# A change to a kernel

A Trainium2 kernel in Tile. Each change is traced through the code before it is run; then its result is given, and at the end why.

## The inputs

From the reference program:

~~~python
D_MODEL = 1024
BATCH = 1
SEQ = 512
DEPTH = 1
DEC_BATCH = 8
DEC_SEQ = 8
PAST_LEN = 4096
PAGE_SIZE = 128
SSM_INNER = D_MODEL
SSM_HEAD_DIM = 64
SSM_HEADS = SSM_INNER // SSM_HEAD_DIM
SSM_GROUPS = 2
SSM_STATE = 128
SSM_CONV = 4
SSM_CHUNK = 64
SSM_CONV_DIM = SSM_INNER + 2 * SSM_GROUPS * SSM_STATE
ML_HEADS = 4
ML_V_DIM = D_MODEL // ML_HEADS
ML_QK_DIM = ML_V_DIM // 2
ML_INNER = ML_HEADS * ML_V_DIM
ML_QK_WIDTH = ML_HEADS * ML_QK_DIM
ML_CHUNK = 64
MIX_WIDTH = SSM_INNER + ML_INNER
IN_WIDTH = SSM_INNER + SSM_CONV_DIM + SSM_HEADS + 2 * ML_QK_WIDTH + ML_INNER + 2 * ML_HEADS + ML_INNER
N_MEM = 256
X_HEADS = 4
X_HEAD_DIM = D_MODEL // X_HEADS
X_WIDTH = X_HEADS * X_HEAD_DIM
FFN_HIDDEN = ((8 * D_MODEL + 3 * 256 - 1) // (3 * 256)) * 256
EPS = 1e-6
kernel_name = 'hymba_ssd_mlstm_memxattn_step'
~~~

The reference program's inputs, by name, type and shape:

~~~text
x_prompt: float32 [1, 512, 1024]
x_sample: float32 [8, 8, 1024]
mem_prompt: float32 [1, 256, 1024]
state_ssm: float32 [1, 8, 16, 64, 128]
state_conv: float32 [1, 8, 3, 1536]
state_mlstm_c: float32 [1, 8, 4, 128, 256]
state_mlstm_n: float32 [1, 8, 4, 128]
state_mlstm_m: float32 [1, 8, 4]
cache_mem_k: float32 [1, 8, 256, 4, 256]
cache_mem_v: float32 [1, 8, 256, 4, 256]
g_pre_mix: float32 [1, 1024]
w_in: float32 [1, 1024, 5656]
conv_w: float32 [1, 4, 1536]
conv_b: float32 [1, 1536]
dt_bias: float32 [1, 16]
a_log: float32 [1, 16]
d_skip: float32 [1, 16]
g_ssm_out: float32 [1, 1024]
b_igate: float32 [1, 4]
b_fgate: float32 [1, 4]
g_mlstm_out: float32 [1, 1024]
w_out: float32 [1, 2048, 1024]
g_post_mix: float32 [1, 1024]
g_mem: float32 [1, 1024]
w_mem_k: float32 [1, 1024, 1024]
w_mem_v: float32 [1, 1024, 1024]
g_pre_x: float32 [1, 1024]
w_xq: float32 [1, 1024, 1024]
w_xo: float32 [1, 1024, 1024]
g_post_x: float32 [1, 1024]
g_pre_ffn: float32 [1, 1024]
w_gate: float32 [1, 1024, 2816]
w_up: float32 [1, 1024, 2816]
w_down: float32 [1, 2816, 1024]
g_post_ffn: float32 [1, 1024]
~~~

## The kernel

This version passes the check below. Parts that the changes do not touch are left out, as marked.

~~~python
from contextlib import ExitStack
import ml_dtypes
import numpy as np
import concourse.bacc as bacc
import concourse.bass as bass
import concourse.tile as tile
from concourse import mybir
from concourse.bass_utils import run_bass_kernel_spmd
F32 = mybir.dt.float32
F32R = mybir.dt.float32r
BF16 = mybir.dt.bfloat16
AF = mybir.ActivationFunctionType
ALU = mybir.AluOpType
AX = mybir.AxisListType
PSUM = bass.MemoryType.PSUM
P = 128
T = 576
# ... lines 18 to 20 left out
KT = 8
# ... lines 22 to 94 left out
def build(nc, tc, ctx, I, O):
    V, A, G, S, TE = nc.vector, nc.scalar, nc.gpsimd, nc.sync, nc.tensor
    mm = TE.matmul
    cp = ctx.enter_context(tc.tile_pool(name="const", bufs=1))
    wp = ctx.enter_context(tc.tile_pool(name="weights", bufs=1))
    big = ctx.enter_context(tc.tile_pool(name="big", bufs=1))
# ... lines 101 to 106 left out
    def SL(slot, name, dt=F32, shape=(P, KT, T)):
        return big.tile(list(shape), dt, name=name, tag="s%d" % slot, bufs=1)
# ... lines 109 to 134 left out
            raw = wp.tile([P, 1024], F32, name="raw", tag="raw", bufs=2)
# ... lines 136 to 139 left out
        hi, lo = [(pool or wp).tile([P, 1024], F32R, name=k, tag=k, bufs=NWX if pool else 3) for k in ("whi", "wlo")]
# ... lines 141 to 148 left out
    def split(hi, lo, src, eng=None):
        A.copy(hi, src)
        (eng or V).tensor_tensor(lo, src, hi.bitcast(F32), op=ALU.subtract)
# ... lines 152 to 169 left out
    pows, ssq_mm, rops, rows = [], [], [], []
    def rstd_cols(ssq, chunks, name, d=1024.0, alloc=None):
# ... lines 172 to 186 left out
        V.tensor_tensor(a, y, y, op=ALU.mult)
        V.scalar_tensor_tensor(a, a, -0.5, v, op0=ALU.mult, op1=ALU.mult)
        rops.append(V.scalar_tensor_tensor(r, a, 1.5, y, op0=ALU.add, op1=ALU.mult))
# ... lines 190 to 202 left out
        s = pool.tile([P, w], F32, name=name, tag="ssq", bufs=2)
        return s
    def add_sq(pool, ssq, src, j, w=T, eng=None, t0=0, q=None):
# ... lines 206 to 209 left out
                q = pool.tile([P, T if w > 320 else 320], F32, name="sq", tag="sq", bufs=2)
# ... lines 211 to 218 left out
    ml = stv.enter_context(tc.tile_pool(name="ml", bufs=1, reuse_waits="tile"))
# ... lines 220 to 241 left out
    wi = [[wp.tile([P, 1024], F32R, name=k, tag=k, bufs=3) for k in ("whi", "wlo")] for _ in range(2)]
    raws = [wp.tile([P, 1024], F32, name="raw", tag="raw", bufs=2) for _ in range(2)]
# ... lines 244 to 269 left out
    st = ExitStack()
    sp = st.enter_context(tc.tile_pool(name="startp", bufs=1, reuse_waits="tile"))
    ssqx = sp.tile([P, 640], F32, name="ssqx")
    G.memset(ssqx[:, T:640], 1.0)
    with tc.high_priority(offset=300), tc.issue_after(uhk.ins), tc.issue_after(ulk.ins):
# ... lines 275 to 279 left out
    with tc.issue_after(stop.ins), tc.high_priority(offset=300):
# ... lines 281 to 287 left out
    with tc.issue_after(last[0].ins), tc.issue_after(last[1].ins):
        w3 = split_w(I["win"][4], cut=1024)
    ps0.append([BP("ps_in")[:, :256], None])
    stop = gemm(ps0[3][0], [(*w3, KT)], U, UL, 0, 256)
    with tc.issue_after(stop.ins), tc.high_priority(offset=300):
        rstd_rows(rx, CHUNKS, rxb)
    st.close()
    def in_tile(i, evac, cut=CUT):
        if i < 5:
            for (t0, n), ps in zip(HALVES, ps0[i - 1]):
                if ps is None:
# ... lines 299 to 302 left out
        else:
            with tc.issue_after(pows[0].ins), tc.issue_after(rops[0].ins):
                w = split_w(I["win"][i], cut=cut, acc=True)
# ... lines 306 to 310 left out
    bcp = stb.enter_context(tc.tile_pool(name="bcp", bufs=1, reuse_waits="tile"))
# ... lines 312 to 314 left out
    gp_ = stgp.enter_context(tc.tile_pool(name="gates", bufs=1, reuse_waits="tile"))
# ... lines 316 to 321 left out
    def gate_tile():
        with tc.issue_after(rops[0].ins):
            hi, lo = split_w(I["win"][0], cut=1024)
        h3, l3 = [w.rearrange("p (k c) -> p k c", c=P) for w in (hi, lo)]
        V.tensor_copy(h3[:, :, 64:104], l3[:, :, 0:40])
        for t0, n in HALVES:
            ps = GP("ps_in")[:, :n]
            for k in range(KT):
                mm(ps[0:104, :], h3[:, k, 0:104], U(k, t0, n), start=k == 0, stop=k == KT - 1, skip_group_check=True)
                mm(ps[0:40, :], h3[:, k, 0:40], UL(k, t0, n), start=False, stop=k == KT - 1, skip_group_check=True)
# ... lines 332 to 335 left out
            A.activation(xc, xc, AF.Identity, bias=gb[0:40, :], scale=C32("sgn")[0:40, :])
    st = ExitStack()
    cv = st.enter_context(tc.tile_pool(name="conv", bufs=1, reuse_waits="tile"))
    convo = cv.tile([P, 12, 27], F32, name="convo")
    cst = cv.tile([P, 12, NB, 3], F32, name="cst")
    S.dma_start(cst, I["convst"])
    def conv_tile(j, dst):
# ... lines 343 to 356 left out
        A.activation(ac[:, 0:600], cb[:, 0:600], AF.Identity, scale=PAR("convw", 4 * j), bias=PAR("convb", j))
# ... lines 358 to 363 left out
    qk = SL(1, "qk")
# ... lines 365 to 375 left out
    st.close()
# ... lines 377 to 379 left out
    S.dma_start(rmask, I["rmask"])
# ... lines 381 to 385 left out
    A.activation(e1, e1, AF.Exp, scale=-1.0)
    pl = row("pl", 36)
    V.tensor_scalar(pl, e1, L1P[9], None, op0=ALU.mult)
    for k in range(8, -1, -1):
        V.scalar_tensor_tensor(pl, pl, L1P[k], e1, op0=ALU.add, op1=ALU.mult)
    V.scalar_tensor_tensor(pl, x36, 0.0, pl, op0=ALU.max, op1=ALU.add)
# ... lines 392 to 394 left out
    V.tensor_tensor_scan(cum, rmask, la, 0.0, op0=ALU.mult, op1=ALU.add)
    r4 = slice(32, 36)
    r1 = row("r1", 100)
    with tc.issue_after(pows[0].ins):
        G.memset(r1, 0.0)
    A.copy(r1[0:16, :], cum[0:16, :])
    A.copy(r1[32:48, :], pl[0:16, :])
    i2, mrw, mp = row("i2"), row("mrw", tag="xg"), row("mp", tag="pl")
    l2, gpr = row("l2", tag="e1"), row("gpr", tag="rmask")
    G.tensor_copy(l2[r4, :], la[r4, :])
    G.memset(l2[r4, TP:T:8], NEG)
# ... lines 406 to 409 left out
    V.tensor_tensor_scan(mrw[r4, :], l2[r4, :], i2[r4, :], 0.0, op0=ALU.add, op1=ALU.max)
# ... lines 411 to 415 left out
    V.tensor_tensor(sx[r4, :], cum[r4, :], mrw[r4, :], op=ALU.subtract)
    V.tensor_tensor(sx[r4, :], sx[r4, :], mp[r4, :], op=ALU.add)
    V.tensor_tensor(gpr[r4, :], ig[r4, :], cum[r4, :], op=ALU.subtract)
    V.tensor_tensor(gpr[r4, :], gpr[r4, :], mp[r4, :], op=ALU.subtract)
    r2 = row("r2", 4, tag="i2")
    A.copy(r1[64:68, :], gpr[r4, :])
    A.copy(r1[96:100, :], sx[r4, :])
    A.copy(r2, mrw[r4, :])
    V.tensor_copy(cdup, cum[0:16, TP:T].unsqueeze(1).to_broadcast([16, 2, TS]))
    A.copy(mrow, r2[:, TP:T])
    btt, d1t = row("btt", 48, BF16, tag="ig"), row("d1t", 48, tag="e1")
    for st_, src, n in ((cumst, cum[0:16, :], 16), (sxst, sx[r4, :], 4)):
# ... lines 428 to 432 left out
        V.tensor_tensor(d1, src, bt, op=ALU.subtract)
        V.tensor_copy(bt, d1)
        A.copy(st_[32:32 + n, :], bt)
        V.tensor_tensor(d1, d1, bt, op=ALU.subtract)
        A.copy(st_[64:64 + n, :], d1)
    with tc.high_priority(offset=1000):
        psc = MP("ps_ct")
        for c in range(4):
            TE.transpose(psc[:, c * 104:c * 104 + 100], r1[:, c * P:(c + 1) * P], ident[0:100, 0:100])
            TE.transpose(psc[:, c * 104 + 100:c * 104 + 104], r2[:, c * P:(c + 1) * P], ident[0:4, 0:4])
        A.copy(CT[:, 0:4, :], psc[:, 0:416].rearrange("p (c k) -> p c k", c=4))
        psc = MP("ps_ct2")
        TE.transpose(psc[:TS, 0:100], r1[:, TP:T], ident[0:100, 0:100])
        TE.transpose(psc[:TS, 100:104], r2[:, TP:T], ident[0:4, 0:4])
# ... lines 447 to 450 left out
        V.tensor_tensor(wend[:, 0:4, :], en[:, :, 0:16], CT[:, 0:4, 0:16], op=ALU.subtract)
# ... lines 452 to 456 left out
        V.tensor_tensor(wend[:TS, 4, :], pse[:TS, 0:16], CT[:TS, 4, 0:16], op=ALU.subtract)
# ... lines 458 to 462 left out
        A.activation(expnm, CT[:, 0:4, 100:104], AF.Exp, scale=-1.0)
        V.tensor_scalar(ncum, CT[:, 0:4, 0:16], -1.0, None, op0=ALU.mult)
    S.dma_start(O["mo"][:, 0:1], r2[:, 511:512])
    S.dma_start(O["mo"][:, 1:9], r2[:, 519:576:8])
    stgp.close()
    y = xs
    st = ExitStack()
    sd = st.enter_context(tc.tile_pool(name="ssd", bufs=1, reuse_waits="tile"))
    maskp4 = C16("maskp").unsqueeze(1).to_broadcast([P, 4, P])
    def ssd_prompt(g):
# ... lines 473 to 485 left out
        for c in range(4):
# ... lines 487 to 492 left out
            xdt.append(xd)
# ... lines 494 to 504 left out
            hs.append(h)
        S.dma_start(O["ssmp"][:, g * 512:(g + 1) * 512], hs[4].rearrange("p h k -> p (h k)"))
        for j in range(4):
# ... lines 508 to 510 left out
            for k in range(2):
# ... lines 512 to 520 left out
                lms.append(lm)
# ... lines 522 to 540 left out
    def stacks(pool, a, b, hb, nb=1):
# ... lines 542 to 547 left out
        V.tensor_tensor(sa_[l, :], a[r, :], sa_[r, :].bitcast(F32), op=ALU.subtract)
        A.copy(sb_[r, :], b[r, :])
        V.tensor_tensor(sb_[o, :], b[r, :], sb_[r, :].bitcast(F32), op=ALU.subtract)
# ... lines 551 to 553 left out
    sd = st2.enter_context(tc.tile_pool(name="ssds", bufs=1, side="right", reuse_waits="tile"))
# ... lines 555 to 579 left out
    for g in range(2):
# ... lines 581 to 587 left out
        V.tensor_tensor(lm, pb3[:TS], CT[:TS, 4, 8 * g:8 * g + 8].unsqueeze(2).to_broadcast([TS, 8, TS]), op=ALU.subtract)
        G.tensor_tensor(lm, lm, masks8, op=ALU.add)
# ... lines 590 to 607 left out
    for b in range(4):
        hns = [sd.tile([P, 16, 64], F32, name="h0", tag="t4", bufs=3) for _ in range(2)]
        for hb in range(2):
            S.dma_start(hns[hb], I["h0"][4 * hb + b])
# ... lines 612 to 617 left out
        for hb in range(2):
            bb, hn, (bst, xst) = 4 * hb + b, hns[hb], hbs[hb]
            bm = sd.tile([96, 256], F32R, name="bm", tag="bm", bufs=1)
            A.activation(bm, bst.bitcast(F32), AF.Copy, scale=C32("bmask")[:96, b:b + 1])
# ... lines 622 to 637 left out
    st.close()
    stb.close()
    zp = stv.enter_context(tc.tile_pool(name="zp", bufs=1, reuse_waits="tile"))
    for j in range(1, 8):
        qk_tile(j)
    vt4 = SL(2, "vt4", F32, (P, 4, 4, 258))
# ... lines 644 to 669 left out
    def v_evac(h):
        def ev(c, ps):
            if c < 4:
                for i in range(2):
                    A.activation(vt4[:, c + i, h, 0:256], ps[:, 256 * i:256 * i + 256], AF.Copy, scale=rx[:, c + i:c + i + 1])
            else:
                A.copy(vts[:TS, h, 0:256], ps[TS:P, 0:256])
                V.tensor_tensor(vts[:TS, h, 0:256], vts[:TS, h, 0:256], ps[:TS, 0:256], op=ALU.add)
                A.activation(vts[:TS, h, 0:256], vts[:TS, h, 0:256], AF.Copy, scale=rx[:TS, 4:5])
        return ev
    for h in range(4):
        gemm_tok(I["wv"][h], U, UL, CHUNKS, v_evac(h), True)
    st = ExitStack()
    mp_ = st.enter_context(tc.tile_pool(name="mlp", bufs=1, reuse_waits="tile"))
# ... lines 684 to 691 left out
        V.tensor_tensor(d, d, ex, op=ALU.max)
# ... lines 693 to 696 left out
        V.tensor_tensor(v, d, d, op=ALU.mult)
        V.tensor_tensor(v, v, ss, op=ALU.mult)
        V.tensor_scalar(v, v, 1.0 / 256.0, EPS, op0=ALU.mult, op1=ALU.add)
        G.tensor_tensor(yy, v, C32("nhalf")[:, :n4], op=ALU.pow)
        V.tensor_tensor(a, yy, yy, op=ALU.mult)
        V.scalar_tensor_tensor(a, a, -0.5, v, op0=ALU.mult, op1=ALU.mult)
        V.scalar_tensor_tensor(a, a, 1.5, yy, op0=ALU.add, op1=ALU.mult)
        V.tensor_tensor(a, a, d, op=ALU.mult)
# ... lines 705 to 721 left out
        V.tensor_tensor(dm, dm, pss, op=ALU.mult)
# ... lines 723 to 754 left out
    ms = st2.enter_context(tc.tile_pool(name="mls", bufs=1, side="right", reuse_waits="tile"))
# ... lines 756 to 765 left out
    G.tensor_tensor(ds_, ds_, masks4, op=ALU.add)
# ... lines 767 to 782 left out
    for hb in range(2):
# ... lines 784 to 789 left out
        for b in range(4):
            bb = 4 * hb + b
            c0 = ms.tile([P, 4, 258], F32, name="c0", tag="t4", bufs=3)
            S.dma_start(c0, I["c0"][bb])
# ... lines 794 to 797 left out
            A.activation(km, kst.bitcast(F32), AF.Copy, scale=C32("bmask")[:96, b:b + 1])
# ... lines 799 to 813 left out
        A.activation(ex, psx[:, 0:1], AF.Exp, scale=-1.0)
# ... lines 815 to 822 left out
    st.close()
    def tmp():
        return ml.tile([P, 512], F32, name="tmp", tag="tmp", bufs=2)
    def z_evac(j):
        def ev(t0, n, ps):
            t = tmp()[:, 0:n]
            V.tensor_tensor(ps, ps, rxb[:, t0:t0 + n], op=ALU.mult)
            A.activation(t, ps, AF.Tanh, scale=0.5)
            V.scalar_tensor_tensor(t, t, 1.0, ps, op0=ALU.add, op1=ALU.mult)
            yj = y[:, j, t0:t0 + n]
            V.scalar_tensor_tensor(yj, t, 0.5, yj, op0=ALU.mult, op1=ALU.mult)
            add_sq(None, ssqg[j // 4], yj, j % 4, n, t0=t0, q=t)
        return ev
    ssqg = [zp.tile([P, 640], F32, name="ssqg%d" % g) for g in range(2)]
    for g in range(2):
        G.memset(ssqg[g][:, T:640], 1.0)
    for j in range(8):
        in_tile(21 + j, z_evac(j))
    big0 = ctx.enter_context(tc.tile_pool(name="big0", bufs=1, side="right", reuse_waits="tile"))
    def SL0(name, dt=F32R):
        return big0.tile([P, KT, T], dt, name=name, tag="s0", bufs=1)
    wk = ExitStack()
    wq = wk.enter_context(tc.tile_pool(name="wq", bufs=1, side="right", reuse_waits="tile"))
    mixs_h = SL0("mixs_h")
    mixs_l = SL(2, "mixs_l", F32R)
    gn_rc = {}
    def gn_stats(g):
        gn_rc[g] = ssqg[g], rstd_cols([ssqg[g]], CHUNKS, "rg%d" % g, 512.0, GP)
    def gn_apply(g):
        rb, rc = gn_rc[g]
        rb = rb[:, 0:T]
# ... lines 854 to 867 stand in the diff
    mixm_l = SL(4, "mixm_l", F32R)
    ogs = ml.tile([P, KT, TS], F32, name="ogs")
    def og_evac(j):
        def ev(t0, n, ps):
            t = tmp()[:, 0:n]
            V.tensor_tensor(t, ps, rxb[:, t0:t0 + n], op=ALU.mult)
            A.activation(t, t, AF.Tanh, scale=0.5)
            hm = qk[:, 4 * (j % 2) + j // 2, t0:t0 + 256]
            V.scalar_tensor_tensor(hm, t[:, 0:256], 1.0, hm, op0=ALU.add, op1=ALU.mult)
            if t0:
                G.tensor_copy(ogs[:, j, :], t[:, 256:320])
        return ev
    GN = {0: lambda: gn_stats(0), 1: lambda: gn_stats(1), 2: lambda: gn_apply(0), 4: lambda: gn_apply(1)}
# ... lines 881 to 889 left out
    ph = ctx.enter_context(tc.tile_pool(name="rows", bufs=1, reuse_waits="tile"))
    spb.close()
    pn.append(ctx.enter_context(tc.tile_pool(name="pn", bufs=1, space=PSUM, reuse_waits="tile")))
    def ssq_tile(name):
        ssq = ph.tile([P, 640], F32, name=name, tag="ssq", bufs=2)
# ... lines 895 to 905 left out
    def pre_parts(i, x, h_, l_, gain, js=range(8)):
        t0, n = HALVES[i]
        c = slice(t0, t0 + n)
        for j in js:
            A.activation(h_[:, j, c], x[:, j, c], AF.Copy, scale=PAR(gain, j))
            V.scalar_tensor_tensor(l_[:, j, c], x[:, j, c], PAR(gain, j), h_[:, j, c].bitcast(F32),
                                   op0=ALU.mult, op1=ALU.subtract)
    def pre_sums(i, x, ssq, js=range(8)):
        t0, n = HALVES[i]
        for j in js:
            add_sq(ph, ssq, x[:, j, t0:t0 + n], j, n, t0=t0)
# ... lines 917 to 919 left out
        rstd_rows(rc, HCHUNKS[i], rb, B1)
        return rc
    def rb_tile(name):
        return ph.tile([P, T], F32, name=name, tag="rb", bufs=2)
    recent = {}
    def weights(key, src, n=1024, pool=None, cut=CUT, acc=False):
        for kept in recent.values():
            for k, w in kept:
                if k == key:
                    return w
        kept = recent.setdefault(pool, [])
        kept.append((key, split_w(src, n, cut, acc, pool)))
# ... lines 932 to 938 stand in the diff
           ("u", 5)]
    pre = dr.tile([P, len(PRE), 1024], F32, name="pre")
    evs, ahead = [], []
    def presplit(n):
        while ahead:
            n_, c, t_ = ahead.pop(0)
            h_ = at.tile([P, 1024], F32R, name="preh", tag="prh", bufs=1)
            with tc.issue_after(evs[-1].ins):
                A.copy(h_[:, c], t_[:, c])
            V.tensor_tensor(t_[:, c], t_[:, c], h_[:, c].bitcast(F32), op=ALU.subtract)
            G.dma_start(pre[:, n_, c], t_[:, c])
        for _ in range(n):
            n_ = turns.pop(0)
            k, j = PRE[n_]
            c = slice(512 if j == 5 else 0, 1024)
            t_ = at.tile([P, 1024], F32, name="prel", tag=("pr", "prl", "mv")[n_ % 3], bufs=1)
# ... lines 955 to 961 stand in the diff
        def __init__(s, j):
            s.j = j
            s.r1 = wp.tile([P, 1024], F32, name="raw", tag="raw", bufs=2)
# ... lines 965 to 989 stand in the diff
                mm(ps, fh[:, c], b[0][:, k, :], start=start and k == 0, stop=False, skip_group_check=True)
                mm(ps, fh[:, c], b[1][:, k, :], start=False, stop=False, skip_group_check=True)
                m = mm(ps, fl[:, c], b[0][:, k, :], start=False, stop=k == 3, skip_group_check=True)
            return m
        def out(s, a, i):
            return f[:, s.j + a, EH[i]]
        def keep(s, a, i, ps):
# ... lines 997 to 1021 stand in the diff
            hm, g_ = qk[:, 4 * (j % 2) + j // 2, EH[i]], ghalf[:, j:j + 1]
# ... lines 1023 to 1054 stand in the diff
            V.scalar_tensor_tensor(memh[:, 1, k, :], memraw[:, k, :], PAR("g_mem", k), memh[:, 0, k, :].bitcast(F32),
                                   op0=ALU.mult, op1=ALU.subtract)
            add_sq(ph, ssqm, memraw[:, k, :], k, 256)
    rmem = {}
    def memory_norm():
        rmem[0] = rstd_cols([ssqm], CHUNKS[:2], "rmem", alloc=B1)
        rstd_rows(rmem[0], CHUNKS[:2], rmem_b, B1)
    def o2_evac(j):
        def ev(t0, n, ps):
            fj = f[:, j, t0:t0 + n]
            V.tensor_tensor(fj, fj, ps, op=ALU.add)
            add_sq(ph, ssq, fj, j, n, t0=t0)
            evs.append(A.activation(fj, fj, AF.Copy, scale=PAR("g_pmix", j)))
        return ev
    def out2(j, i):
        return gemm2([(*weights(("o", j), I["wout"][j, 1], cut=1024), KT)], act(mixm_h), act(mixm_l), o2_evac(j), "ps_o2", [i])
    rb, rb2 = rb_tile("po_rb"), rb_tile("p2_rb")
    ssq2 = ssq_tile("ssq2")
    def wm_split(i):
        split_w(I["wmk"][6 + i] if i < 2 else I["wmv"][3][:, i - 2, :], to=wm[i])
    def chain2(i, js):
# ... lines 1076 to 1086 stand in the diff
            S.dma_start(memraw[:, k:k + 2, :], I["memT"][:, k:k + 2, :])
    out2(0, 1)
    out2(1, 1)
    presplit(2)
    wmh, wml = SL0("wmh").rearrange("p k t -> p (k t)"), SL(2, "wml", F32R).rearrange("p k t -> p (k t)")
    wm = [(wmh[:, 1024 * i:1024 * i + 1024], wml[:, 1024 * i:1024 * i + 1024]) for i in range(4)]
    wm_split(0)
    wm_split(1)
    for j in range(2, 4):
        out2(j, 1)
        out2(j, 0)
        presplit(2 * (j < 3))
        memory(range(4 * j - 8, 4 * j - 4))
        wm_split(j)
    memory_norm()
    x = SL(1, "x1")
    S.dma_start(x[:, 0:4, :], I["xT"][:, 0:4, :])
    S.dma_start(x[:, 4:8, :], I["xT"][:, 4:8, :])
    for j in range(4, 8):
        out2(j, 1)
    m = out2(7, 0)
    with tc.issue_after(m.ins):
        rc = rstd_cols([ssq], HCHUNKS[1], "po1", alloc=B0)
    m = out2(6, 0)
    with tc.issue_after(m.ins):
        rstd_rows(rc, HCHUNKS[1], rb, B0)
    u2h = SL(3, "u2h", F32R)
    u2l = SL(4, "u2l", F32R)
    chain2(1, range(0, 4))
    out2(5, 0)
# ... lines 1117 to 1123 stand in the diff
    def mem_key(h, ws=None):
        mk = aq.tile([P, 2, 2, 256], F32R, name="mk", tag="mk", bufs=1)
        mo = aq.tile([P, 2, 256], F32, name="mko", tag="mo", bufs=2)
        for kk in range(2):
            ps = GP("ps_mk")[:, 0:256]
            m = gemm(ps, [(*(ws[kk] if ws else split_w(I["wmk"][2 * h + kk])), KT)], mem_act(0), mem_act(1), 0, 256)
            V.tensor_tensor(mo[:, kk, :], ps, rmem_b, op=ALU.mult)
            split(mk[:, 0, kk, :], mk[:, 1, kk, :], mo[:, kk, :], None if ws else G)
        S.dma_start(O["mk"][:, 2 * h:2 * h + 2, :], mo)
        return (mk, m) if ws else mk
    def mem_value(h, ws=None):
        mv = at.tile([P, 2, 2, 256], F32R, name="mv", tag="mv", bufs=1)
        mo = aq.tile([P, 2, 256], F32, name="mvo", tag="mo", bufs=2)
        def ev(_, ps):
            for c in range(2):
                A.activation(mo[:, c, :], ps[:, c * 256:(c + 1) * 256], AF.Copy, scale=rmem[0][:, c:c + 1])
            split(mv[:, 0], mv[:, 1], mo)
            S.dma_start(O["mv"][:, :, h * 256:(h + 1) * 256], mo)
        m = gemm_tok(I["wmv"][h], mem_act(0), mem_act(1), CHUNKS[:2], ev, units=ws)
        return (mv, m) if ws else mv
    qh = SL0("qh")
    ql = SL(2, "ql", F32R)
    qsm = aq.tile([P, 8, TS], F32, name="qsm")
    def xq(j, i):
        return gemm2([(*weights(("xq", j), I["wxq"][j], cut=1024 if i else CUT), KT)], act(u2h), act(u2l), q_evac(j), "ps_xq", [i])
    def q_evac(j):
        def ev(t0, n, ps):
            c = slice(t0, t0 + 256)
            A.copy(qh[:, j, c], ps[:, 0:256])
            V.tensor_tensor(ql[:, j, c], ps[:, 0:256], qh[:, j, c].bitcast(F32), op=ALU.subtract)
# ... lines 1154 to 1157 left out
    scol = aq.tile([P, 4], F32, name="scol")
    nscol = aq.tile([P, 4], F32, name="nscol")
# ... lines 1160 to 1162 left out
    def attn_scores(h, mk):
        pr = at.tile([P, 4, 256], F32, name="pr", tag="pr", bufs=1)
        mx = aq.tile([P, 4], F32, name="mx", tag="mx", bufs=2)
        sm = aq.tile([P, 4], F32, name="sm", tag="sm", bufs=2)
        for tp in range(2):
# ... lines 1168 to 1179 left out
            for t2 in range(2):
                t = 2 * tp + t2
                A.activation(pr[:, t, :], pss[:, t2 * 256:(t2 + 1) * 256], AF.Exp, scale=scol[:, t:t + 1],
# ... lines 1183 to 1188 left out
    def attn_values(h, pr, mv):
        prh = at.tile([P, 2, 512], F32R, name="prh", tag="prh", bufs=1)
        prl = at.tile([P, 2, 512], F32R, name="prl", tag="prl", bufs=1)
        for m in range(2):
# ... lines 1193 to 1195 left out
            split(prh[:, m, :], prl[:, m, :], pst)
        for dv in range(2):
# ... lines 1198 to 1204 left out
            split(oh[:, j, 0:TP], ol[:, j, 0:TP], pso)
    kv = [s5[:, 1024 * i:1024 * i + 1024] for i in range(3)]
    turn = [0]
    def cached(src):
        t_ = kv[turn[0] % len(kv)].rearrange("p (h m) -> p h m", h=4)
        turn[0] += 1
        S.dma_start(t_, src)
        return t_
    def pick(dst, hb, src, lhs, name):
        for pair in range(2):
            ps = (B0, B1)[pair](name)
            for b2 in range(2):
                b = 2 * pair + b2
                o = ps[:, 256 * b2:256 * b2 + 256]
                for d in range(2):
                    t_ = cached(src[4 * hb + b, :, d])
                    for h in range(4):
                        mm(o[32 * h:32 * h + 32, :], lhs(h, d), t_[:, h, :], start=d == 0, stop=d == 1,
# ... lines 1223 to 1230 left out
    def attn_samples_k(hb):
        pr, pt = s5[:, 3072 + 256 * hb:3328 + 256 * hb], s5[:, 3584 + 256 * hb:3840 + 256 * hb]
        pick(pr, hb, I["kc"], lambda h, d: qsm[:, 2 * h + d, 32 * hb:32 * hb + 32], "ps_sa")
        mx = aq.tile([P, 1], F32, name="mxs")
        sm = aq.tile([P, 1], F32, name="sms")
        V.reduce_max(mx, pr, axis=AX.X)
        V.tensor_scalar(mx, mx, -1.0 / 16.0, None, op0=ALU.mult)
        A.activation(pr, pr, AF.Exp, scale=1.0 / 16.0, bias=mx, accum_out=sm)
        V.reciprocal(sm, sm)
        V.tensor_scalar(pr, pr, sm, None, op0=ALU.mult)
# ... lines 1241 to 1244 left out
    def attn_samples_v(hb):
        pt, ot = s5[:, 3584 + 256 * hb:3840 + 256 * hb], s5[:, 4096 + 256 * hb:4352 + 256 * hb]
        tt = slice(TP + 32 * hb, TP + 32 * hb + 32)
        pick(ot, hb, I["vc"], lambda h, m: pt[:, m * P + 32 * h:m * P + 32 * h + 32], "ps_os")
# ... lines 1249 to 1255 left out
        V.tensor_tensor(ol4, p4, oh4.bitcast(F32), op=ALU.subtract)
# ... lines 1257 to 1259 left out
    mv, m = mem_value(3, wm[2:])
# ... lines 1261 to 1292 left out
        pr = attn_scores(h, mk)
# ... lines 1294 to 1301 left out
    st.close()
    bx = ctx.enter_context(tc.tile_pool(name="bx", bufs=1, reuse_waits="tile"))
    wxs = ExitStack()
    wx = wxs.enter_context(tc.tile_pool(name="wx", bufs=1, reuse_waits="tile"))
    f = SL(4, "f_xo")
    ssq = ssq_tile("ssqxo")
    def xo(j, i, pool=None):
        t0, n = EHALVES[i]
        ps, w = GP("ps_xo")[:, :n], weights(("xo", j), I["wxo"][j], pool=pool, cut=1024)
        def step(k0, k1):
# ... lines 1312 to 1314 left out
            add_sq(ph, ssq, ps, j if i == 0 else XO1.index(j), n, t0=t0)
            return m, A.activation(f[:, j, t0:t0 + n], ps, AF.Copy, scale=PAR("g_postx", j))
        return step
    u3h = SL(3, "u3h", F32R)
    u3l = SL(5, "u3l", F32R)
# ... lines 1320 to 1328 left out
    def at_(p, fn, *a):
        plan.append((p, len(plan), lambda: fn(*a)))
    W, B = {}, {}
    def load(key, src):
        W[key] = wp.tile([P, 1024], F32, name="raw", tag="raw", bufs=2)
        S.dma_start(W[key], src)
    def cast(key, low, pool=None):
        hi, lo = [(pool or wp).tile([P, 1024], F32R, name=k, tag=k, bufs=NWX if pool else 3) for k in ("whi", "wlo")]
# ... lines 1337 to 1341 left out
    def low3(u):
        hi, lo = w3[:, 2 * u, :], w3[:, 2 * u + 1, :]
        V.tensor_tensor(lo, W["gu"[u], 3], hi.bitcast(F32), op=ALU.subtract)
        W["gu"[u], 3] = hi, lo
    def product(key, bank, i, k, xh, xl, order=None):
        t0, n = EHALVES[i]
        if k == 0:
            B[key, i] = bank[0]("ps_" + bank[1])[:, :n]
# ... lines 1350 to 1362 left out
        V.tensor_tensor(a, y, y, op=ALU.mult)
        V.scalar_tensor_tensor(a, a, -0.5, v, op0=ALU.mult, op1=ALU.mult)
        V.scalar_tensor_tensor(r, a, 1.5, y, op0=ALU.add, op1=ALU.mult)
# ... lines 1366 to 1382 left out
        V.tensor_tensor(c, c, o, op=ALU.add)
# ... lines 1384 to 1393 left out
    def low(i, j):
        V.tensor_tensor(u3l[:, j, E[i]], f[:, j, E[i]], u3h[:, j, E[i]].bitcast(F32), op=ALU.subtract)
# ... lines 1396 to 1405 left out
    def xo_evac(n_, j):
        ps = B[("xo", j), 1]
        q = ph.tile([P, 320], F32, name="sq", tag="sq", bufs=2)[:, :288]
        A.activation(q if n_ else ssq[:, E[1]], ps, AF.Square)
        A.activation(f[:, j, E[1]], ps, AF.Copy, scale=PAR("g_postx", j))
# ... lines 1411 to 1415 left out
    for n_, j in enumerate(XO1):
# ... lines 1417 to 1432 left out
    H = []
# ... lines 1434 to 1437 left out
    def hidden(j, i):
        if not H:
            H.extend((SL0("hh0"), SL(2, "hl0", F32R)))
        split(H[0][:, j, E[i]], H[1][:, j, E[i]], ct[:, (j + i) % 2, :])
# ... lines 1442 to 1460 left out
    for n_, (key, p) in enumerate(order):
        src = I[{"xo": "wxo", "g": "wgate", "u": "wup"}[key[0]]][key[1]]
# ... lines 1463 to 1469 left out
    def minus(out, a, b):
        V.tensor_tensor(out, a, b, op=ALU.subtract)
    blocks = {}
    def parts(n_):
        k = 5 if n_ < 3 else 1
        if k not in blocks:
            blocks[k] = bx.tile([P, 16, 288], F32R, name="b5", tag="b5") if k == 5 else SL(1, "b1", F32R, (P, 16, 288))
        return [blocks[k][:, 4 * m:4 * m + 4, :] for m in ((2, 3), (0, 1), (0, 1), (2, 3))[n_ - 1]]
    def high(n_, src):
        A.copy(parts(n_)[0], src)
    def lows(n_, src):
        hi, lo = parts(n_)
        V.tensor_tensor(lo, src, hi.bitcast(F32), op=ALU.subtract)
    b11, b21, b22 = [[t_[:, 4 * k:4 * k + 4, c] for t_ in (u3h, u3l)] for k, c in ((0, E[0]), (1, E[0]), (1, E[1]))]
    for p, out, a, b in ((17.1, B11, B12, B11), (17.5, B12, B22, B12), (17.95, B22, B22, B11), (18.4, B21, B21, B22)):
        at_(p, minus, out, a, b)
    for n_, p, q, src in ((3, 17.95, 18.8, B12), (4, 18.85, 19.25, B21), (1, 21.05, 21.45, B11), (2, 21.5, 22.3, B22)):
# ... lines 1487 to 1491 left out
    def K3(t_):
        return t_.rearrange("p (k c) -> p k c", c=P)
    class Pair:
        def __init__(s, j, up, hh, hl):
            s.j, s.up, s.hh, s.hl = j, up, hh, hl
            s.src = I["wup" if up else "wgate"]
            s.r1 = wp.tile([P, 1024], F32, name="raw", tag="raw", bufs=2)
            S.dma_start(s.r1, s.src[j])
        def load(s):
            s.r2 = fp.tile([P, 1024], F32, name="rawx", tag="rawx", bufs=2)
            S.dma_start(s.r2, s.src[s.j + 1])
            s.l1 = fp.tile([P, 1024], F32R, name="wacc", tag="wacc", bufs=2)
            s.low(s.l1, s.r1, s.j)
        def low(s, out, raw, j, c=slice(0, 1024)):
            if ("gu"[s.up], j) in PRE:
                G.dma_start(out, pre[:, PRE.index(("gu"[s.up], j)), c])
            else:
                A.activation(out, raw, AF.Copy, scale=-1.0)
                G.dma_start(out, s.src[j, :, c], accum_op=ALU.add)
        def high1(s):
            s.h1 = wp.tile([P, 1024], F32R, name="whi", tag="whi", bufs=3)
            A.copy(s.h1, s.r1)
        def sums(s):
            V.tensor_tensor(sw[:, LB], s.r2[:, LA], s.r2[:, LB], op=ALU.add)
            V.tensor_tensor(sw[:, LA], sw[:, LB], s.r1[:, LA], op=ALU.subtract)
        def parts2(s):
            s.h2, s.l2 = [wp.tile([P, 1024], F32R, name=k, tag=k, bufs=3) for k in ("whi", "wlo")]
            split(s.h2, s.l2, sw)
        def diffs(s):
            V.tensor_tensor(s.r2[:, LA], s.r1[:, LA], s.r2[:, LA], op=ALU.subtract)
            V.tensor_tensor(s.r1[:, LB], s.r1[:, LB], sw[:, LA], op=ALU.subtract)
        def place3(s):
            s.h3, s.l3 = [wp.tile([P, 1024], F32R, name=k, tag=k, bufs=3) for k in ("whi", "wlo")]
            s.low(s.l3[:, LA], s.r2[:, LB], s.j + 1, LB)
        def parts3(s):
            s.h4, s.ls = [t_[:, 0:4, 288 + P * s.up:416 + P * s.up] for t_ in (u3h, u3l)]
            A.copy(s.h3, s.r2)
            V.tensor_tensor(s.ls, K3(s.r2[:, LA]), K3(s.h3[:, LA]).bitcast(F32), op=ALU.subtract)
        def parts4(s):
            split(s.h4, K3(s.l3[:, LB]), K3(s.r1[:, LB]))
        def factor(s, w):
            if w == 6:
                return s.h4, K3(s.l3[:, LB])
            t_ = [getattr(s, k + "123"[w // 2]) for k in "hl"]
            c = LB if w % 2 else LA
            return K3(t_[0][:, c]), s.ls if w == 4 else K3(t_[1][:, LA if w == 5 else c])
        def prepare(s):
            for step in (s.load, s.place3, s.high1, s.sums, s.parts2, s.diffs, s.parts3, s.parts4):
                step()
        def bank(s):
            return (MP if s.up else GP)("ps_u" if s.up else "ps_g")[:, :288]
        def mul(s, ps, w, b, start=True):
            fh, fl = s.factor(w)
            for k in range(4):
                wh, wl = fh[:, k, :], fl[:, k, :]
                mm(ps, wh, b[0][:, k, :], start=start and k == 0, stop=False, skip_group_check=True)
                mm(ps, wh, b[1][:, k, :], start=False, stop=False, skip_group_check=True)
                m = mm(ps, wl, b[0][:, k, :], start=False, stop=k == 3, skip_group_check=True)
            return m
        def done(s, a, i, ps, more=None):
            g = gates(s.j)[a][i]
            if not s.up:
                if more is not None:
                    V.tensor_tensor(g, ps, more, op=ALU.add)
                A.activation(g, ps if more is None else g, AF.Silu)
                return
            if more is not None:
                t_ = ct[:, 1, :]
                V.tensor_tensor(t_, ps, more, op=ALU.add)
                ps = t_
            V.tensor_tensor(g, g, ps, op=ALU.mult)
            k = (s.j + a) % 8
            split(s.hh[:, k, E[i]], s.hl[:, k, E[i]], g)
        def early(s):
            s.x, y = s.bank(), s.bank()
            s.mul(s.x, 0, b11)
            c = cc[:, 0:288]
            A.copy(c, s.x)
            s.mul(y, 1, b21)
            s.done(0, 0, y, c)
        def mid(s):
            s.mul(s.x, 2, parts(2), False)
            s.c2, c3 = ct[:, 0, :], cc[:, 288:576]
            s.ev2 = A.copy(s.c2, s.x)
            s.z = s.bank()
            s.mul(s.z, 3, parts(1))
            s.mul(s.x, 4, parts(3), False)
            s.ev3 = A.copy(c3, s.x)
            s.done(1, 1, s.z, c3)
        def late(s):
            s.mul(s.x, 5, parts(4), False)
            s.done(1, 0, s.x)
            s.mul(s.z, 6, b22, False)
            s.done(0, 1, s.z, s.c2)
    def pairs(js, hh, hl, last=None):
        for j in js:
            for up in range(2):
                if last and j == 4:
                    continue
                with tc.issue_after((pp[1].ev2 if up else pp[0].ev3).ins) if j == 6 else ExitStack():
                    p = Pair(j, up, hh, hl)
                    p.prepare()
                p.early()
                if last:
                    last.late()
                p.mid()
                last = p
        return last
    def down_part(c, nk, j, i, ps, w, k0, k1):
        t0, n = HALVES[i]
        return gemm(ps, [(*w, nk)], act(hh), act(hl), t0, n, k0, k1)
    def down_chunk(c, nk, order, last, w_of, evac):
# ... lines 1604 to 1608 left out
        for n_, (j, i) in enumerate(order[:3]):
            down_part(c, nk, j, i, get(j, i), w_of(j), 0, n1)
            if n_ == 0:
                last.late()
        for n_, (j, i) in enumerate(order):
# ... lines 1614 to 1623 left out
    for n_ in range(2):
        at_(14.0 + n_ / 10, lambda n_: pp.append(Pair(4, n_, *H)), n_)
    for p, n_, step in ((19.05, 0, "load"), (19.1, 1, "load"), (21.9, 0, "sums"), (22.05, 0, "high1"), (22.6, 0, "diffs"),
                        (23.0, 0, "place3"), (23.05, 0, "parts2"), (23.9, 1, "sums"), (24.1, 0, "parts3"),
                        (24.45, 0, "parts4"), (24.48, 0, "early"), (24.97, 1, "high1"), (25.0, 0, "mid"),
                        (25.4, 1, "diffs"), (26.05, 1, "parts2"), (26.48, 1, "early"), (27.5, 0, "late"),
                        (28.05, 1, "place3"), (28.1, 1, "parts3"), (28.45, 1, "parts4"), (28.5, 1, "mid")):
        at_(p, lambda n_, step: getattr(pp[n_], step)(), n_, step)
    plan.sort()
    with tc.manual_schedule(engines={TE.engine, A.engine, V.engine, G.engine, S.engine}):
# ... lines 1634 to 1637 left out
        fp = ctx.enter_context(tc.tile_pool(name="ffn", bufs=1, reuse_waits="tile"))
        gt = fp.tile([P, 8, 288], F32, name="gt")
        sw = fp.tile([P, 1024], F32, name="sw")
# ... lines 1641 to 1644 left out
    hh, hl = H
    f2 = SL(4, "f_ffn")
    for c, (js, ev) in enumerate((((4, 6), ev_first), ((8, 10, 12, 14), ev_add))):
        if c:
            hh, hl = SL0("hh%d" % c), SL(2, "hl%d" % c, F32R)
        last = pairs(js, hh, hl, None if c else pp[1])
        w_of = lambda j: weights(("d", j, c), I["wdown"][j, :, 1024 * c:1024 * c + 1024], cut=1024)
        down_chunk(c, 8, [(j, i) for j in range(8) for i in (1, 0)], last, w_of, ev)
    hh, hl = SL0("hh2"), SL(2, "hl2", F32R)
    last = pairs((16, 18, 20), hh, hl)
    wdh = SL(1, "wdh", F32R, (P, 6, 768))
    wdl = bx.tile([P, 16, 288], F32R, name="wdl", tag="b5").rearrange("p a b -> p (a b)").rearrange("p (j c) -> p j c", c=768)
    x2 = SL(3, "x2")
# ... lines 1658 to 1660 left out
    def w_of(j):
        if j not in kept:
            src = I["wdown"][j, :, 2048:2816]
            raw = fp.tile([P, 1024], F32, name="rawx", tag="rawx", bufs=2) if j % 2 else None
            kept[j] = split_w(src, 768, 768, raw=raw, to=None if j > 5 else (wdh[:, j, :], wdl[:, j, :]))
        return kept[j]
    def down_evac(n_, j, i, ps, m):
        t0, n = HALVES[i]
        fj = f2[:, j, t0:t0 + n]
        V.tensor_tensor(fj, fj, ps, op=ALU.add)
        e = add_sq(ph, ssqf, fj, n_, n, t0=t0)
        A.activation(fj, fj, AF.Copy, scale=PAR("g_postffn", j))
# ... lines 1673 to 1678 left out
    def root(name, terms, chunks):
        n, ps = len(chunks), B0("ps_ss")
        for c, (t0, _) in enumerate(chunks):
            for m, (t_, b) in enumerate(terms):
# ... lines 1683 to 1690 left out
        V.tensor_tensor(a, y, y, op=ALU.mult)
        V.scalar_tensor_tensor(a, a, -0.5, v, op0=ALU.mult, op1=ALU.mult)
        V.scalar_tensor_tensor(r, a, 1.5, y, op0=ALU.add, op1=ALU.mult)
# ... lines 1694 to 1704 left out
        V.tensor_tensor(fj, fj, tail[j], op=ALU.add)
        if j:
            squares[j] = ph.tile([P, 320], F32, name="sq", tag="sq", bufs=2)[:, :256]
        A.activation(squares[j] if j else ssqf[:, 0:256], fj, AF.Square)
        A.activation(fj, fj, AF.Copy, scale=PAR("g_postffn", j))
# ... lines 1710 to 1714 left out
        V.tensor_tensor(c, c, o, op=ALU.add)
# ... lines 1716 to 1728 left out
    parts = [(c, d) for c in range(2) for d in range(2)]
# ... lines 1730 to 1735 left out
    def x_rows(i):
        if i % 2 == 0:
            xr.append(wp.tile([P, 2, 4, P], F32, name="raw", tag="raw", bufs=2))
# ... lines 1739 to 1745 left out
        V.scalar_tensor_tensor(o, ft[i], rc, o, op0=ALU.mult, op1=ALU.add)
# ... lines 1747 to 1749 left out
        (A if i in (1, 3) else S).dma_start(O["y0"][c, :, 4 * d:4 * d + 4, :], xt[i][0])
# ... lines 1751 to 1835 left out
    mv = r["mv"].transpose(1, 0, 2).reshape(1, 1, 256, 4, 256)
# ... lines 1837 to 1848 left out
def kernel(**inputs):
    arrays = pack(inputs)
    nc = bacc.Bacc("TRN2", target_bir_lowering=False, num_devices=1)
    I = {k: nc.dram_tensor(k, v.shape, mybir.dt.from_np(v.dtype), kind="ExternalInput").ap() for k, v in arrays.items()}
# ... lines 1853 to 1858 left out
~~~

## The check

Each version is built for the chip and then run in the instruction-level simulator with its race detector on. The run must end, and the outputs must be finite and agree with the reference within bounds. A version can fail by a data race, a semaphore race, a deadlock, NaN or inf, wrong values, a read of memory that it has not written, or a refusal by the build. The simulator fills memory that was never written with NaN and refuses most reads of bytes that still belong to an earlier tile. Tile gives a tile its slot at its first write; tiles of one tag take their slots in the order in which the code first writes them, while other ready work may be reordered; a deadlock over slots is found when the kernel is built. The race detector takes semaphore waits and drains, with what follows from them, as order. Queue order serves between TensorE's matmuls and transposes, except in the row-tile case below; on another engine it does not order a compute instruction's write after an earlier compute instruction's read, whatever the distance. It also counts as data races, when nothing orders them, two engines on one PSUM bank and 32-partition quadrant, reads included; two matmuls from different row tiles of one tiling mode into one bank and quadrant; and two Pool instructions in which different Q7 cores both read or both write the same 16 partitions, the cores being counted from each operand's start partition. A wait on an engine's compute instruction covers its earlier compute instructions. Most reads of SBUF or PSUM bytes last written under another tensor's name are refused, padding included.

## Change 1, to the kernel above

~~~diff
--- before.py
+++ after.py
@@ -854,14 +854,13 @@
         rstd_rows(rc, CHUNKS, rb, GP)
         for j in range(4 * g, 4 * g + 4):
             V.scalar_tensor_tensor(y[:, j, :], y[:, j, :], PAR("g_ssm", j), rb, op0=ALU.mult, op1=ALU.mult)
-        if g == 0:
-            split(*ablock(0, 0), Y[0][0])
-            G.tensor_tensor(Y[0][0], Y[0][1], Y[0][0], op=ALU.subtract)
-            split(*ablock(0, 1), Y[0][0])
+        if g:
+            G.tensor_tensor(Y[0][1], Y[1][1], Y[0][1], op=ALU.subtract)
     EH = [slice(t0, t0 + n) for t0, n in EHALVES]
     Y = [[y[:, 4 * k:4 * k + 4, c] for c in EH] for k in range(2)]
-    def ablock(k, i):
-        return [t_[:, 4 * k:4 * k + 4, EH[i]] for t_ in (mixs_h, mixs_l)]
+    def blk(t_, k, i):
+        return t_[:, 4 * k:4 * k + 4, EH[i]]
+    P11, PT1, PT2, P22 = [[blk(t_, *ki) for t_ in (mixs_h, mixs_l)] for ki in ((0, 0), (0, 1), (1, 0), (1, 1))]
     def cblock(k, i):
         return [t_[:, 4 * k:4 * k + 4, EH[i]] for t_ in (mixm_h, mixm_l)]
     mixm_h = SL(3, "mixm_h", F32R)
@@ -932,7 +931,7 @@
         if len(kept) > (NWX if pool else 3):
             kept.pop(0)
         return kept[-1][1]
-    f = SL(5, "f_mix")
+    f = y
     st = ExitStack()
     at = st.enter_context(tc.tile_pool(name="attn", bufs=1, reuse_waits="tile"))
     PRE = [("xo", 0), ("xo", 1), ("g", 0), ("u", 0), ("g", 1), ("u", 1), ("g", 2), ("u", 2), ("g", 4), ("g", 5), ("u", 4),
@@ -955,7 +954,6 @@
             G.dma_start(t_[:, c], I[{"xo": "wxo", "g": "wgate", "u": "wup"}[k]][j][:, c])
             ahead.append((n_, c, t_))
     turns = list(range(len(PRE)))
-    memh = at.tile([P, 2, KT, 256], F32R, name="memhl")
     rmem_b = at.tile([P, 256], F32, name="rmem_b")
     ssqm, ssq = ssq_tile("ssqm"), ssq_tile("ssqo")
     class Mix:
@@ -965,25 +963,33 @@
             s.r2 = wq.tile([P, 1024], F32, name="rawx", tag="rawx", bufs=2)
             for m, r in enumerate((s.r1, s.r2)):
                 loads.append(S.dma_start(r, I["wout"][j + m, 0]))
-            s.h1, s.l1 = s.parts()
-            split(s.h1, s.l1, s.r1)
-            t_ = wq.tile([P, 1024], F32, name="sw", tag="sw")
-            G.tensor_tensor(t_[:, QB], s.r2[:, QA], s.r2[:, QB], op=ALU.add)
-            G.tensor_tensor(t_[:, QA], t_[:, QB], s.r1[:, QA], op=ALU.subtract)
-            s.h2, s.l2 = s.parts()
+            s.h1, s.l1 = s.parts(wp, 3)
+            A.copy(s.h1, s.r1)
+            if j < 4:
+                A.activation(s.l1, s.h1.bitcast(F32), AF.Copy, scale=-1.0)
+                G.dma_start(s.l1, I["wout"][j, 0], accum_op=ALU.add)
+            else:
+                V.tensor_tensor(s.l1, s.r1, s.h1.bitcast(F32), op=ALU.subtract)
+        def sums(s):
+            s.t = t_ = wq.tile([P, 1024], F32, name="sw", tag="sw")
+            e = G if s.j else V
+            e.tensor_tensor(t_[:, QB], s.r2[:, QA], s.r2[:, QB], op=ALU.add)
+            e.tensor_tensor(t_[:, QA], t_[:, QB], s.r1[:, QA], op=ALU.subtract)
+            G.tensor_tensor(s.r2[:, QA], s.r1[:, QA], s.r2[:, QA], op=ALU.subtract)
+            G.tensor_tensor(s.r1[:, QB], s.r1[:, QB], t_[:, QA], op=ALU.subtract)
+            s.h2, s.l2 = s.parts(wq, 2)
             split(s.h2, s.l2, t_)
-            G.tensor_tensor(s.r2[:, QA], s.r1[:, QA], s.r2[:, QA], op=ALU.subtract)
-            s.h3, s.l3 = s.parts()
+        def rest(s):
+            s.h3, s.l3 = s.parts(wp, 3)
             split(s.h3, s.l3, s.r2)
-            G.tensor_tensor(s.r1[:, QB], s.r1[:, QB], t_[:, QA], op=ALU.subtract)
             s.h4, s.l4 = [wq.tile([P, 512], F32R, name=k, tag=k) for k in ("h4", "l4")]
             split(s.h4, s.l4, s.r1[:, QB])
-        def parts(s):
-            return [wp.tile([P, 1024], F32R, name=k, tag=k, bufs=3) for k in ("whi", "wlo")]
+        def parts(s, pool, bufs):
+            return [pool.tile([P, 1024], F32R, name=k, tag=k, bufs=bufs) for k in ("whi", "wlo")]
         def bank(s):
             return (MP if s.j % 4 else GP)("ps_o1")[:, :288]
         def mul(s, ps, w, b, start=True):
-            fh, fl = ((s.h1, s.l1), (s.h2, s.l2), (s.h3, s.l3), (s.h4, s.l4))[w // 2]
+            fh, fl = [getattr(s, k + "1234"[w // 2]) for k in "hl"]
             c0 = 4 * (w % 2)
             for k in range(4):
                 c = slice((c0 + k) * P, (c0 + k + 1) * P)
@@ -997,25 +1003,33 @@
             evs.append(A.copy(s.out(a, i), ps))
         def plus(s, a, i, ps):
             V.tensor_tensor(s.out(a, i), s.out(a, i), ps, op=ALU.add)
-        def early(s):
-            s.x, z = s.bank(), s.bank()
-            s.mul(s.x, 0, ablock(0, 0))
-            s.keep(0, 0, s.x)
-            s.mul(z, 1, ablock(1, 0))
-            s.plus(0, 0, z)
-        def mid(s):
-            s.mul(s.x, 2, cblock(1, 0), False)
-            s.keep(0, 1, s.x)
+        def first(s, c=None):
+            s.x, s.c = s.bank(), s.out(0, 0) if c is None else c
+            s.mul(s.x, 0, P11)
+            evs.append(A.copy(s.c, s.x))
+        def second(s):
+            z = s.bank()
+            s.mul(z, 1, cblock(1, 0))
+            V.tensor_tensor(s.out(0, 0), s.c, z, op=ALU.add)
+        def third(s):
+            s.mul(s.x, 2, PT2, False)
+        def fourth(s):
             s.z = s.bank()
-            s.mul(s.z, 3, ablock(0, 1))
-            s.mul(s.x, 4, cblock(1, 1), False)
+            s.mul(s.z, 3, PT1)
+        def fifth(s):
+            s.mul(s.x, 4, cblock(0, 1), False)
             s.keep(1, 1, s.x)
             s.plus(1, 1, s.z)
         def late(s):
-            s.mul(s.x, 5, cblock(0, 1), False)
+            s.mul(s.x, 5, cblock(1, 1), False)
             s.keep(1, 0, s.x)
-            s.mul(s.z, 6, ablock(1, 1), False)
+            s.mul(s.z, 6, P22, False)
             s.plus(0, 1, s.z)
+        def mid(s):
+            s.third()
+            s.keep(0, 1, s.x)
+            s.fourth()
+            s.fifth()
     QA, QB = slice(0, 512), slice(512, 1024)
     def mixm(k, i):
         for j in range(4 * k, 4 * k + 4):
@@ -1023,32 +1037,47 @@
             h_, l_ = mixm_h[:, j, EH[i]], mixm_l[:, j, EH[i]]
             A.activation(h_, hm, AF.Copy, scale=g_)
             V.scalar_tensor_tensor(l_, hm, g_, h_.bitcast(F32), op0=ALU.mult, op1=ALU.subtract)
-    split(*ablock(1, 0), Y[1][0])
-    V.tensor_tensor(Y[0][0], Y[1][1], Y[0][0], op=ALU.subtract)
-    split(*cblock(1, 0), Y[0][0])
+    split(*P11, Y[0][0])
+    V.tensor_tensor(Y[0][0], Y[0][1], Y[0][0], op=ALU.add)
+    ms_ = [Mix(0), Mix(2)]
+    ms_[0].first(wq.tile([P, 288], F32, name="c"))
+    split(*PT2, Y[0][0])
+    split(*P22, Y[1][1], G)
+    G.tensor_tensor(Y[1][1], Y[1][1], Y[0][0], op=ALU.subtract)
+    ms_[0].sums()
+    ms_[1].first(ph.tile([P, 320], F32, name="sq", tag="sq", bufs=2)[:, :288])
+    ms_[0].third()
+    ms_[1].sums()
+    split(*PT1, Y[1][1])
+    ms_[1].third()
+    ms_[0].fourth()
+    split(*cblock(1, 0), Y[1][0])
     G.tensor_tensor(Y[1][0], Y[1][0], Y[0][0], op=ALU.subtract)
-    V.tensor_tensor(Y[0][1], Y[1][1], Y[0][1], op=ALU.subtract)
-    split(*cblock(1, 1), Y[0][1])
-    pr_ = [Mix(0)]
-    pr_[0].early()
-    split(*cblock(0, 1), Y[1][0])
-    split(*ablock(1, 1), Y[1][1])
-    pr_.append(Mix(2))
-    pr_[1].early()
+    split(*cblock(0, 1), Y[0][1])
+    ms_[0].keep(0, 1, ms_[0].x)
+    ms_[1].keep(0, 1, ms_[1].x)
+    ms_[0].rest()
+    ms_[1].rest()
+    ms_[1].fourth()
+    ms_[0].second()
+    ms_[1].second()
+    split(*cblock(1, 1), Y[1][0])
     presplit(2)
-    pr_[0].mid()
-    pr_[0].late()
-    pr_[1].mid()
+    ms_[0].fifth()
+    ms_[0].late()
+    ms_[1].fifth()
     mixm(0, 0)
     for n_ in (2, 3):
         presplit(2)
-        pr_.append(Mix(2 * n_))
-        pr_[n_].early()
-        pr_[n_ - 1].late()
-        pr_[n_].mid()
+        ms_.append(Mix(2 * n_))
+        ms_[n_].sums()
+        ms_[n_].rest()
+        ms_[n_].first()
+        ms_[n_].second()
+        ms_[n_ - 1].late()
+        ms_[n_].mid()
     presplit(2)
     mixm(1, 0)
-    mixm(1, 1)
     def memory(ks):
         for k in ks:
             A.activation(memh[:, 0, k, :], memraw[:, k, :], AF.Copy, scale=PAR("g_mem", k))
@@ -1076,11 +1105,14 @@
         for j in js:
             post_add(i, f, x, rb, [j], False)
             pre_parts(i, x, u2h, u2l, "g_prex", [j])
+    ms_[3].late()
+    mixm(0, 1)
+    mixm(1, 1)
     out2(0, 0)
-    pr_[3].late()
     out2(1, 0)
-    mixm(0, 1)
     wk.close()
+    aq = st.enter_context(tc.tile_pool(name="attn2", bufs=1, reuse_waits="tile"))
+    memh = aq.tile([P, 2, KT, 256], F32R, name="memhl")
     memraw = SL(1, "memraw", F32, (P, KT, 256))
     for k in range(0, 8, 2):
         with tc.issue_after(loads[-1].ins):
@@ -1117,7 +1149,6 @@
     chain2(1, range(4, 8))
     out2(4, 0)
     rc2 = {}
-    aq = st.enter_context(tc.tile_pool(name="attn2", bufs=1, reuse_waits="tile"))
     s5 = SL(5, "kva", F32, (P, 4608))
     def mem_act(i):
         return lambda k, t0, n: memh[:, i, k, t0:t0 + n]
~~~

### Trace

1. The hunks in order.
 - `gn_apply`: the g==0 splits go; at g==1 `G.tensor_tensor(Y[0][1], Y[1][1], Y[0][1])` is added. `ablock` becomes `P11, PT1, PT2, P22`, views of mixs_h/mixs_l.
 - `f = y` replaces `SL(5,"f_mix")`.
 - `memh` (2·8·256·4 = 16384 B) leaves `at` for `aq`, now opened after `wk.close()`.
 - `Mix`: the constructor is cut into init, `sums` and `rest`; h2/l2 move to wq tags whi/wlo with bufs=2; l1 for j<4 is made by an accumulating DMA; `mul` uses getattr.
 - `early`/`mid` become first to fifth; the main sequence is rewritten.
 - The last `late` and `mixm(0,1)` move before `out2(0,0)`; `mixm(1,1)`, already before it, now comes after both.

2. Algebra, old. Let B11, B12, B21, B22 be Y[0][0], Y[0][1], Y[1][0], Y[1][1]. The old operands by w were: 0 B11; 1 B21; 2 T2 = B22-(B12-B11); 3 T1 = B12-B11; 4 T3 = B22-B12; 5 T4 = B21-T2; 6 B22.

3. Algebra, new. `gn_apply(1)` makes Y01 = B22-B12 = T3; by then both halves are normalised, as GN runs apply(0) at 2 and apply(1) at 4. `split(*P11, Y[0][0])` takes B11. The V add gives Y00 = T3+B11 = T2, split into PT2. P22 takes Y11 = B22 before `G.tensor_tensor(Y[1][1], Y[1][1], Y[0][0])` makes B22-T2 = T1, split into PT1. cblock(1,0) takes Y10 = B21 before it becomes B21-T2 = T4, split into cblock(1,1); cblock(0,1) takes T3. The muls use 0 P11, 1 cblock(1,0), 2 PT2, 3 PT1, 4 cblock(0,1), 5 cblock(1,1), 6 P22: all seven match step 2.

4. Does `f = y` let an output overwrite an operand not yet split? For j=0 and 2 outputs lie in channel tiles 0..3, that is Y00 and Y01.
 - `first` avoids Y00: Mix(0) uses the wq tile "c", Mix(2) the ph "sq" tile.
 - `ms_[0].keep(0,1, ...)` writes y[:,0,288:576], in Y01; the last reader of Y01, `split(*cblock(0,1), Y[0][1])`, is on the line above.
 - `second` writes y[:,0,0:288], in Y00; its last reader, `G.tensor_tensor(Y[1][0], Y[1][0], Y[0][0])`, is earlier.
 - `fifth` and `late` write channel 1 (and 0) after that.
 - Mix(4).first has c None and writes y[:,4,0:288], in Y10; `split(*cblock(1,1), Y[1][0])` precedes it. Y11 was last read by the PT1 split.
 The write-after-read pairs are on one tile, so Tile orders them by semaphores. The overwrite suspicion does not hold.

5. Is y's storage still alive in `chain2`? xs's creation is left out. At this point slots 1 to 4 hold qk, mixs_l, mixm_h and mixm_l, while y is still read, so y is in none of them; memraw, x1, wml, u2h and u2l therefore cannot displace it. If it is slot 5, `SL(5,"kva")` waits for its release, as it did for f_mix. Shape matches y[:, j, t0:t0+n] uses.

6. Accumulation, Mix(0). `first` starts x with w0, s.c is copied, `third` adds w2, the explicit `keep(0,1, ms_[0].x)` reads x before `fifth` adds w4, then keep(1,1), then `late` adds w5 and keep(1,0). s.z starts with w3, is added at (1,1), gains w6 and is added at (0,1). `second` makes C11 = s.c + z, with one PSUM input. Mix(4) and Mix(6): first, second, then the previous `late`, then `mid` in the order third, keep, fourth, fifth. Mix(6).late follows the loop. Every Mix gets each of the seven products once.

7. Does the sq buffer survive? Mix(2).c is 288 of 320 columns, read in `ms_[1].second()`. Between the two no `add_sq` with ph occurs, and the tag has two buffers; "c" in wq is written once.

8. Weight slots. wp whi with 3: h1(0), h1(2), h3(0), h3(2), h1(4), h3(4), h1(6), h3(6). h3(2) needs h1(0) back, whose last use is `ms_[0].second()`, written after `ms_[1].rest()`. Can that block for ever? That product needs cblock(1,0), split earlier, and a PSUM bank, nothing from h3(2). h4 has one buffer: h4(2) waits for `ms_[0].late()`, also later in the code; late needs h3(0), h4(0), cblocks (0,1) and (1,1), and P22, none from Mix(2). The blocked writes leave the other ready work free to be scheduled, so there is no cycle. The rest: h1(4) follows ms_[1].second; h3(4) follows ms_[0].late; h1(6) and h3(6) follow ms_[2].second and ms_[1].late, both called in trip n_=2. wq h2 with 2: h2(4) follows ms_[0].fourth, h2(6) follows ms_[1].fourth. raw and rawx: r1(4) and r2(4) wait for ms_[0].rest, already issued.

9. PSUM slots. x, s.z and second's z of one Mix may now be live together, three per pool where the old code had two. GP's and MP's buffer counts are left out. With two, z would wait for x to end at `late`. For Mix(0) late needs nothing from `second`. For Mix(2), late needs h3(2), which waits at most for a whi buffer that Mix(0).second or Mix(0).late gives back; neither needs anything from Mix(2). No cycle arises from the printed dependences.

10. Weight arithmetic. `sums` forms t[QB], t[QA], then r2[QA] = r1[QA]-r2[QA] and r1[QB] -= t[QA]; all old values. h1 and, for j≥4, l1 read r1 in the constructor, before r1[QB] changes. For j<4, l1 = -h1, then the DMA adds wout[j,0]: the same source slice as r1, so l1 = w - h1. The Trainium skill's DMA text ties accumulation and casting to GpSimd's queue, which `G.dma_start` satisfies; its warning about another access of the same bytes is met by Tile's dependences on l1. `getattr` with "1234"[w//2] gives h4 for w=6, columns 0..511 of a 512-wide tile.

11. Legality. `split(*P22, Y[1][1], G)` is SBUF only; the GpSimd operands cover 128 partitions from 0, so each core keeps its own 16 partitions throughout. No PSUM operand goes to G.

12. mixm timing. mixm(0,0) writes cblock(0,0), unused by Mix. mixm(1,0) replaces cblock(1,0) after Mix(6).second. mixm(0,1) and (1,1) replace T3 and T4 after `ms_[3].late()`. out2 comes after all four, and `memraw = SL(1)` after the qk reads.

13. memh. `memory` is first called in the j=2 loop, after memh exists; it writes before mem_act reads. mixs_h and mixs_l give way to wmh and wml after the last late.

14. Space: wq grows by 4·4096 + 1152 = 17536 B, at shrinks by 16384 B, net 1152 B while both are open; memh in aq only returns after wk.close, leaving at+aq as before. The total is in omitted lines, so it cannot be formed.

15. Weighing. No certain fault was found. The riskiest new access is the output written in place over y, closed by `split(*cblock(0,1), Y[0][1])` before the keeps and `split(*cblock(1,1), Y[1][0])` before Mix(4). The residue is space, by about 1.1 KiB, and unseen PSUM counts. The forecast is that the check passes.

Verdict before the run: it passes the check (chance of passing: 82 in 100).

### Result

The version passed the check. It also gave the right result on a Trainium2 chip.

## Why change 1 passed

A near version deadlocked:

~~~text
DeadlockException: Deadlock detected!
Tile mixs_l_4265 (needed by I-4887, InstTensorTensor from kernel.py::151) is waiting for a slot of tag 's2' of pool 'big' (bufs=1); all of that tag's slots are held by traw_4264.
Tile rawx_5268 (needed by I-5270, InstDMACopy from kernel.py::970) is waiting for a slot of tag 'rawx' (without tag= or offset=, a tile's tag is its name) of pool 'wq' (bufs=2); all of that tag's slots are held by rawx_4930, rawx_5137.
Tile raw_5267 (needed by I-5269, InstDMACopy from kernel.py::970) is waiting for a slot of tag 'raw' (without tag= or offset=, a tile's tag is its name) of pool 'weights' (bufs=2); all of that tag's slots are held by raw_4929, raw_5136.
[cut]
~~~

From that version to this one (the hunks that bear on the fault; 6 others are left out):

~~~diff
--- before.py
+++ after.py
@@ -845,5 +845,4 @@
     wq = wk.enter_context(tc.tile_pool(name="wq", bufs=1, side="right", reuse_waits="tile"))
     mixs_h = SL0("mixs_h")
-    traw = SL(2, "traw")
     mixs_l = SL(2, "mixs_l", F32R)
     gn_rc = {}
@@ -858,13 +857,9 @@
         if g:
             G.tensor_tensor(Y[0][1], Y[1][1], Y[0][1], op=ALU.subtract)
-            for (k, i), a, b, op in (((1, 0), Y[0][1], Y[0][0], ALU.add), ((0, 1), Y[1][1], None, ALU.subtract),
-                                     ((1, 1), Y[1][0], None, ALU.subtract)):
-                G.tensor_tensor(raw_block(k, i), a, raw_block(1, 0) if b is None else b, op=op)
     EH = [slice(t0, t0 + n) for t0, n in EHALVES]
     Y = [[y[:, 4 * k:4 * k + 4, c] for c in EH] for k in range(2)]
-    def ablock(k, i):
-        return [t_[:, 4 * k:4 * k + 4, EH[i]] for t_ in (mixs_h, mixs_l)]
-    def raw_block(k, i):
-        return traw[:, 4 * k:4 * k + 4, EH[i]]
+    def blk(t_, k, i):
+        return t_[:, 4 * k:4 * k + 4, EH[i]]
+    P11, PT1, PT2, P22 = [[blk(t_, *ki) for t_ in (mixs_h, mixs_l)] for ki in ((0, 0), (0, 1), (1, 0), (1, 1))]
     def cblock(k, i):
         return [t_[:, 4 * k:4 * k + 4, EH[i]] for t_ in (mixm_h, mixm_l)]
@@ -1035,21 +1038,29 @@
             A.activation(h_, hm, AF.Copy, scale=g_)
             V.scalar_tensor_tensor(l_, hm, g_, h_.bitcast(F32), op0=ALU.mult, op1=ALU.subtract)
-    split(*ablock(0, 0), Y[0][0])
-    ms_ = [Mix(0)]
-    ms_[0].first()
-    split(ablock(1, 0)[0], ablock(1, 0)[1], raw_block(1, 0))
-    ms_.append(Mix(2))
-    ms_[1].first()
+    split(*P11, Y[0][0])
+    V.tensor_tensor(Y[0][0], Y[0][1], Y[0][0], op=ALU.add)
+    ms_ = [Mix(0), Mix(2)]
+    ms_[0].first(wq.tile([P, 288], F32, name="c"))
+    split(*PT2, Y[0][0])
+    split(*P22, Y[1][1], G)
+    G.tensor_tensor(Y[1][1], Y[1][1], Y[0][0], op=ALU.subtract)
+    ms_[0].sums()
+    ms_[1].first(ph.tile([P, 320], F32, name="sq", tag="sq", bufs=2)[:, :288])
     ms_[0].third()
-    split(ablock(0, 1)[0], ablock(0, 1)[1], raw_block(0, 1))
+    ms_[1].sums()
+    split(*PT1, Y[1][1])
     ms_[1].third()
     ms_[0].fourth()
     split(*cblock(1, 0), Y[1][0])
+    G.tensor_tensor(Y[1][0], Y[1][0], Y[0][0], op=ALU.subtract)
     split(*cblock(0, 1), Y[0][1])
+    ms_[0].keep(0, 1, ms_[0].x)
+    ms_[1].keep(0, 1, ms_[1].x)
+    ms_[0].rest()
+    ms_[1].rest()
     ms_[1].fourth()
     ms_[0].second()
-    split(*cblock(1, 1), Y[1][1])
     ms_[1].second()
-    split(ablock(1, 1)[0], ablock(1, 1)[1], raw_block(1, 1))
+    split(*cblock(1, 1), Y[1][0])
     presplit(2)
     ms_[0].fifth()
~~~

The easiest place to break was where the temporary blocks live while they are split into mixs_h and mixs_l.

The near version kept them in `traw = SL(2, "traw")` and allocated `mixs_l = SL(2, "mixs_l", F32R)` in the same slot; `SL` gives tag s2 with `bufs=1`. The message says mixs_l_4265 waits for tag 's2', held by traw_4264; I-4887 is the subtraction in `split`, likely the one in `split(*ablock(0, 0), Y[0][0])`. traw is free only after its last reads, such as `split(ablock(1, 1)[0], ablock(1, 1)[1], raw_block(1, 1))`, and those splits themselves write mixs_l. Each tile needs the other first. The raw and rawx waits at Mix's loads likely follow from it.

The rule comes from the code and the message: a one-slot tag cannot hold a tile whose reader writes its successor.

The passing version has no traw. It forms T3, T2, T1 and T4 inside y, as in `V.tensor_tensor(Y[0][0], Y[0][1], Y[0][0], op=ALU.add)` after `split(*P11, Y[0][0])`, so mixs_l does not wait on its own source. With `f = y`, `split(*cblock(0, 1), Y[0][1])` before the keeps and `split(*cblock(1, 1), Y[1][0])` before Mix(4) take the last operands, T3 and T4, before an output replaces them.

The trace in hindsight. The forecast was right. Steps 3 and 4 decided it: the seven operands match the old ones, and each block of y is split before an output overwrites it. Step 8 rightly found the forward slot waits of h3(2) and h4(2) free of a cycle.



Step 9 rested on the left-out PSUM buffer counts, step 14 on a total that cannot be formed, and step 5 on the unseen slot of xs. The pass settles that the build finds space and no deadlock, and the chip run gave the right result; the actual counts and y's slot stay unprinted.

To carry over. When a change stages temporaries in a tile that shares a one-buffer tag with the tile they are split into, check whether the last read of the first needs the first write of the second. When outputs replace operands in place, find each block's last reader.
